# A change to a kernel

A Trainium2 kernel in raw Bass. Each change is traced through the code before it is run; then its result is given, and at the end why.

## The inputs

From the reference program:

~~~python
D_MODEL = 1024
BATCH = 1
SEQ = 256
DEPTH = 2
D_MIX = D_MODEL
HG_HEADS = 4
HG_DK = 64
HG_DV = 64
HG_QK = HG_HEADS * HG_DK
HG_W = HG_HEADS * HG_DV
GD_HEADS = 4
GD_DK = 128
GD_DV = 128
GD_QK = GD_HEADS * GD_DK
GD_W = GD_HEADS * GD_DV
RG_W = D_MIX - HG_W - GD_W
RG_BLOCKS = 4
RG_BD = RG_W // RG_BLOCKS
RG_C = 8.0
CONV_W = 4
D_FF = 2816
CHUNK = 64
EPS = 1e-6
SPLIT_SIZES = (HG_QK, HG_QK, HG_W, HG_W, GD_QK, GD_QK, GD_W, GD_W, GD_HEADS, GD_HEADS, RG_W, RG_W)
SPLIT_POINTS = tuple(int(p) for p in np.cumsum(SPLIT_SIZES)[:-1])
N_IN = int(sum(SPLIT_SIZES))
DEPTH_2 = 1
PLE_DIM = 256
RET_HEADS = 4
RET_QK_DIM = 256
RET_V_DIM = 512
RET_CHUNK = 128
RET_ROPE_BASE = 10000.0
DIL_GROUPS = ((128, 1), (512, 4), (2048, 16))
DIL_SLOTS = 8
DIL_HEAD_DIM = 64
DIL_BLOCK = 128
ROPE_THETA = 500000.0
ROPE_DIM = DIL_HEAD_DIM // 4
D_FF_2 = 4 * D_MODEL
RET_QK_W = RET_HEADS * RET_QK_DIM
RET_V_W = RET_HEADS * RET_V_DIM
DIL_HEADS = len(DIL_GROUPS) * DIL_SLOTS
def setup_inputs(seed=0):
    out = dict(first_inputs(seed))
    for name, value in second_inputs(seed + 1).items():
        if name != "x":
            out[name + "_2"] = value
    return out
def setup_inputs(seed=0):
    import zlib
    import numpy as np
    out = dict(_drawn_inputs(seed))
    spreads = {}
    factors = {'hg_norm_w': 4.696,
     'gd_norm_w': 3.373,
     'rg_br': 6.645,
     'rg_bi': 4.56,
     'norm_ffn2': 3.65,
     'b_gate_2': 8.0,
     'g_post_mix_2': 4.082,
     'g_pre_mlp_2': 12.963,
     'g_post_mlp_2': 19.656,
     'g_pre_ple_2': 33.549,
     'b_ple_gate_2': 64.0,
     'g_post_ple_2': 25.806}
    for name, (base, spread) in spreads.items():
        noise = np.random.default_rng([zlib.crc32(name.encode()), seed]).standard_normal(out[name].shape)
        drawn = base * np.exp(spread * noise) if base else spread * noise
        out[name] = jnp.asarray(drawn.astype(out[name].dtype))
    for name, factor in factors.items():
        out[name] = (out[name] * factor).astype(out[name].dtype)
    return out
~~~

## The kernel

This version passes the check below. Parts that the changes do not touch are left out, as marked.

~~~python
from contextlib import ExitStack
import numpy as np
import concourse.bass as bass
from concourse import mybir
ALU = mybir.AluOpType
ACT = mybir.ActivationFunctionType
AX = mybir.AxisListType
F32 = mybir.dt.float32
F32R = mybir.dt.float32r
I32 = mybir.dt.int32
P = 128
T = 256
NT = T // P
D = 1024
KD = D // P
DEPTH = 2
D_FF = 2816
PC = 256
PANEL = KD * PC
# ... lines 20 to 50 left out
def shape_constants():
# ... lines 52 to 77 left out
    for j in range(2):
        for window, dil in ((128, 1), (512, 4), (2048, 16)):
            dist = q + j * P - np.arange((j + 1) * P)[None, :]
            ok = (dist >= 0) & (dist % dil == 0) & (dist // dil <= window // dil)
            parts.append(np.where(ok, 0, -1e30))
    return c, decay.reshape(P, -1).astype(f), np.concatenate(parts, 1).astype(f)
def build(nc, ap, out, stop_at=None):
    ctx = ExitStack()
    with ctx:
        def sb(name, shape, dt=F32):
            return ctx.enter_context(nc.sbuf_tensor(name, shape, dt))
        sems = {}
        def sem(name):
            if name not in sems:
                sems[name] = ctx.enter_context(nc.semaphore(name))
            return sems[name]
# ... lines 94 to 101 stand in the diff
        u32 = sb("u32", [P, KD, T])
        sq = sb("sq", [P, KD, T])
        act_t = sb("act_t", [P, 2, 2 * T])
        hid = sb("hid", [P, 2, 2 * T])
        rstd = sb("rstd", [P, T])
        cols = sb("cols", [P, NCOL])
        cst = sb("cst", [P, NCONST])
        rg_w = sb("rg_w_sb", [P, DEPTH * 4 * P])
        gates_c = sb("gates_c", [8, T])
        small = sb("small", [P, 160])
        bias = sb("bias", [P, 2])
        one_row = sb("one_row", [P, P])
        arena = sb("arena", [P, 17450])
        acc = ctx.enter_context(nc.psum_tensor("acc", [P, KD * T], F32))
        colb = ctx.enter_context(nc.psum_tensor("colb", [P, 3, 2 * T], F32))
# ... lines 117 to 119 left out
        def tail(l):
            return [colb[:, (tail_c[l] + i) % 3, :] for i in (2, 0, 1)] + [aux[:, :]]
# ... lines 122 to 141 left out
        z = hid[:, :, :].rearrange("p a (b t) -> p (a b) t", t=T)
# ... lines 143 to 164 left out
        gt = [act_t[0:8, 0, 0:T], act_t[0:8, 0, T:2 * T], act_t[0:8, 1, 0:T], act_t[0:8, 1, T:2 * T]] + \
            [arena[0:8, A1 + T * i:A1 + T * i + T] for i in range(5)]
        de = sq[:, :, :].rearrange("p (s a) t -> p s (a t)", s=4)
        hg_scores = [colb[:, 0, :], colb[:, 1, :], colb[:, 2, :], aux[:, :]]
        hrs = act_t[:, 0, :]
# ... lines 170 to 188 left out
        dtok = arena[:, 9216:9216 + 8 * PC].rearrange("p (s j n) -> p s j n", s=2, j=NT)
# ... lines 190 to 192 left out
        ya = view(13568, KD, T)
        dmask = view(15616, 1, N_DIL)[:, 0, :]
        dcs = view(16768, 2, NT * DIL_HALF)
        dang = view(16800, 4, NT * DIL_HALF)
        drop = view(16864, 4, NT * 4 * DIL_HALF)[:, :, 0:NT * 4 * DIL_HALF]
        sga = view(0, KD, T)
        yb = view(2048, KD, T)
        gate_t = view(2048, KD, T)
        p32 = view(6144, 2, T)
        posc = small[:, 40:42]
        dmax = small[:, 48:64]
        drow = small[:, 64:80]
        drinv = small[:, 80:96]
# ... lines 206 to 234 stand in the diff
            schedule.append(("panel", r))
            return r
        def wide(w, c0, ready, dst):
            nonlocal n_col, n_act
            for half in range(2):
                get = (lambda kk, half=half: u_op(4 * half + kk))
                r = dict(p=len(panels), src=w[:, 4 * half:4 * half + 4, c0:c0 + 2 * PC], kt=KD // 2, nc=2 * PC, kind="W",
                         xop=get, ready=ready, half=half, c=n_col, by="act", dst=dst)
                panels.append(r)
                schedule.append(("panel", r))
            for m in range(NT):
                n_act += 1
                bank_users.append(("act", n_act))
                n_col += 1
            r["n"] = n_act
            return r
        def step(name, **more):
            schedule.append((name, dict(panel=len(panels), nx=count["x"], op=len(ops), **more)))
        def g_op(n_ops):
            def get(kk):
                return tuple(gained_chunk(t, n_ops, kk // 2)[:, kk % 2, :] for t in (op_hi, op_lo))
            return get
        def u_op(kk):
            return u_hi[:, kk, :], u_lo[:, kk, :]
        def fill(**more):
            count["fill"] += 1
            early[0] = EARLY
            early[1] = dict(n=count["fill"], panel=len(panels), ops=len(ops), **more)
# ... lines 263 to 272 left out
        def x_update(kind, **more):
            count["x"] += 1
            step("x_update", kind=kind, group=count["group"], **more)
            if kind in ("half", "whole"):
                acc_reader[0] = ("x_updated", 4 * count["x"])
            if kind == "post":
                count["normed"] += 1
                acc_reader[0] = ("acc_normed", count["normed"])
        def operand(src, ready):
            r = dict(r=len(ops), src=src, ready=ready)
            ops.append(r)
            return r
        def op_tiles(r):
            def get(kk):
                s = r["r"] % OP_SLOTS
                return op_hi[:, s, T * kk:T * kk + T], op_lo[:, s, T * kk:T * kk + T]
            return get
        def kpn(w):
            return w.rearrange("(k p) n -> p k n", p=P)
        def row_gemm_panel(w, i, r, first, last, base=None):
            if r is not None:
                ready = [("op_ready", r["r"] + 1)]
                r["panel"] = len(panels)
                get = op_tiles(r)
            else:
                ready = base[0]
                get = (lambda kk, i=i: base[1](2 * i + kk))
            if first and acc_reader[0]:
                ready = ready + [acc_reader[0]]
            panel(kpn(w)[:, 2 * i:2 * i + 2, :], 2, D, "row", get, ready, first=first, last=last)
            if last:
                count["group"] += 1
        def ffn(layer, gain, gate, up, down):
            f = pre_norm(gain, KD * layer)
# ... lines 307 to 313 stand in the diff
                if (layer, i, gain) == (0, 2, "norm_ffn1"):
# ... lines 315 to 321 stand in the diff
                    row_gemm_panel(down, i - 1, todo, i == 1, False)
                step("op_hi", r=r)
                todo = r
            step("op_lo", r=todo)
            row_gemm_panel(down, n - 1, todo, n == 1, True)
            x_update("half")
        def mixer(l):
            f = pre_norm("norm_mix", KD * l)
            w = kpn(ap["w_in"][l])
            ready = [("u_ready", 4 * f)]
            def cp(c0, n, kind, evac, by="act"):
                return panel(w[:, :, c0:c0 + n], KD, n, kind, u_op, ready, by=by, evac=evac)["n"]
            def y_operand(i, ready):
                r = operand(u32[:, 2 * i:2 * i + 2, :].rearrange("p a b -> p (a b)"), [ready])
# ... lines 336 to 338 left out
            def gd_panel(i):
                return cp(1024 + i * PC, PC, "A", ("copy", gd_in[:, 2 * i:2 * i + 2, 3:], 0))
            b = cp(RGX0, PC, "A", ("copy", rg_in[:, :, 3:], 0))
            e = gd_panel(0)
            for i in range(1, 6):
                n = gd_panel(i)
                if i == 1:
                    cp(GATES0, P, "A", ("copy", gt[0], 0, 8), by="dve")
# ... lines 347 to 355 left out
            d = cp(RGX0 + PC, PC, "A", ("gelu", rgate))
            step("gd_conv", l=l, i=5, evac=e)
            step("gd_ss", l=l)
            cp(256, PC, "A", ("sigmoid", hf))
            step("rg_gates", l=l)
            e = cp(0, PC, "A", ("silu", hq))
            step("spread", l=l)
            step("rg_scan", l=l, evac=d)
            cp(2560, PC, "A", ("silu", z[:, 0:2, :]))
            step("gd_scores", l=l)
            cp(768, PC, "A", ("silu", hgate))
# ... lines 367 to 371 left out
            e = cp(512, PC, "B", ("copy", hv, 0))
# ... lines 373 to 391 left out
            tail_c[l] = n_col
            ready = [("gd_orstd", 2 * l + 1)]
            e = cp(2560 + PC, PC, "A", ("silu", z[:, 2:4, :]))
# ... lines 395 to 409 left out
        def second_block():
# ... lines 411 to 415 left out
            w = kpn(ap["w_in_2"][0])
            ready = [("u_ready", 4 * f)]
            def cp(c0, kind, evac):
                return panel(w[:, :, c0:c0 + PC], KD, PC, kind, u_op, ready, by="act", evac=evac)["n"]
            step("ret_tables")
            for i in range(8):
                e = cp(i * PC, "A", ("copy", rqk[:, 2 * i:2 * i + 2, :], 0))
# ... lines 423 to 426 left out
            for i in range(4):
                e = wide(w, 2048 + 2 * i * PC, ready, rv[:, :, 2 * i * PC:2 * (i + 1) * PC])["n"]
            for i in range(8):
                e = cp(4096 + i * PC, "A", ("silu", rg[:, 2 * i:2 * i + 2, :]))
# ... lines 431 to 436 left out
            for h in range(RET_H):
# ... lines 438 to 445 left out
                for i in range(2):
# ... lines 447 to 449 left out
                    rs[h].append(r)
# ... lines 451 to 455 left out
            for i in range(6):
                r = wide(w, base + 2 * i * PC, ready, dtok[:, i % 2, :, :])
# ... lines 458 to 462 left out
            for i in range(3):
                e = wide(w, base + 3072 + 2 * i * PC, ready, av[:, :, 2 * i * PC:2 * (i + 1) * PC])["n"]
# ... lines 465 to 468 left out
            for i in range(4):
                r = panel(w[:, :, 10752 + i * PC:10752 + (i + 1) * PC], KD, PC, "A", u_op, [], by="act",
                          evac=("gate_bias", act_t[:, i % 2, :], "b_gate_2", 2 * i, i))
# ... lines 472 to 475 left out
            for i in range(2):
# ... lines 477 to 479 left out
                rs.append(r)
# ... lines 481 to 484 left out
            rs_dil = len(ops)
            rs = []
            for i in range(4):
                e = cp(11776 + i * PC, "A", ("gate_bias", sga[:, 2 * i:2 * i + 2, :], "b_gate_2", KD + 2 * i, None))
                step("mixed", i=i, evac=e, dil_op=rs_dil)
                r = operand(u32[:, 2 * i:2 * i + 2, :].rearrange("p a b -> p (a b)"), [("mixed_ready", i + 1)])
                step("op_hi", r=r)
                step("op_lo", r=r)
                rs.append(r)
            for i in range(4):
                row_gemm_panel(ap["w_o_2"][0], i, rs[i], i == 0, i == 3)
            n = norm_sum("acc")
            x_update("post", norm=n, gain="g_post_mix_2")
            if stop_at == "mix2":
                return
            step("load_p")
# ... lines 501 to 507 stand in the diff
                    step("op_hi", r=todo)
                    step("op_lo", r=todo)
                if i:
                    row_gemm_panel(ap["w_down_2"][0], i - 1, todo, i == 1, False)
                r = operand(hid[:, len(ops) % 2, :], [("hid_ready", i + 1)] + [("panel_used", len(panels) + 1)] * (i == 0))
                todo = r
                if i:
                    step("op_hi", r=r)
                    step("op_lo", r=r)
            row_gemm_panel(ap["w_down_2"][0], 15, todo, False, True)
# ... lines 518 to 526 left out
            for i in range(4):
                e = panel(kpn(ap["w_ple_gate_2"][0])[:, :, i * PC:(i + 1) * PC], KD, PC, "A", u_op,
                          [("u_ready", 4 * f)], by="act",
# ... lines 530 to 535 left out
        for i, (what, r) in enumerate(schedule):
            if what == "x_update":
# ... lines 538 to 541 left out
        def col_bank_free(eng, n):
            by, done = bank_users[n]
            eng.wait_ge(sem(f"{by}_evac"), done)
        def bank_done(eng, r, b):
            if b < 3:
                eng.wait_ge(sem("acc_bank"), 3 * (r["group"] - 1) + b + 1)
            else:
                eng.wait_ge(sem("panel_used"), r["panel"])
        def log1p(eng, link, o, e, s, q):
            link(eng.tensor_tensor(s, s, e, ALU.mult))
            link(eng.tensor_tensor(q, s, s, ALU.mult))
            link(eng.tensor_scalar(o, q, 2.0 / 17, 2.0 / 15, ALU.mult, ALU.add))
            for d in (13, 11, 9, 7, 5, 3, 1):
                link(eng.tensor_tensor(o, o, q, ALU.mult))
                link(eng.tensor_scalar(o, o, 2.0 / d, None, ALU.add))
            link(eng.tensor_tensor(o, o, s, ALU.mult))
        def angles(eng, link, ang, turns, o, part, shift_turns, shift):
            magic = 12582912.0
            tt, ts = eng.tensor_tensor, eng.tensor_scalar
            link(ts(turns, ang, 1.0 / (2 * np.pi), shift_turns, ALU.mult, ALU.add))
            link(ts(turns, turns, magic, None, ALU.add))
# ... lines 563 to 566 left out
            link(tt(o, o, ang, ALU.add))
            for c_ in (c2, c3):
                link(ts(part, turns, -c_, None, ALU.mult))
                link(tt(o, o, part, ALU.add))
            link(ts(o, o, shift, 3.1415925, ALU.add, ALU.min))
# ... lines 572 to 574 left out
        def _(sp):
# ... lines 576 to 579 left out
            for what, r in schedule:
                if what == "panel":
# ... lines 582 to 594 left out
        def _(pool):
# ... lines 596 to 605 left out
            def rg_scan(r):
# ... lines 607 to 612 left out
                link(ts(ra, rt, -1.0, 1.0, ALU.mult, ALU.add))
# ... lines 614 to 628 left out
            def rope(r):
                pool.wait_ge(sem("ret_sincos"), 1)
                pool.wait_ge(sem("act_evac"), r["evac"])
                s4, c4 = bc(csin, 1, 4), bc(ccos, 1, 4)
                a, b = sq[:, 0:4, :], sq[:, 4:8, :]
                for i in range(2):
# ... lines 635 to 641 left out
                    tt(x2, x2, a, ALU.add).then_inc(sem("roped"), 1)
# ... lines 643 to 657 left out
                   "load_p": load_p}
            for what, r in schedule:
                if what in run:
                    run[what](r)
        @block.tensor
        def _(pe):
            def mm(o, a, b, start=True, stop=True):
                return pe.matmul(o, a, b, start=start, stop=stop, skip_group_check=True)
            def gemm(r):
                p = r["p"]
                for name, v in r["ready"]:
# ... lines 669 to 675 stand in the diff
                wh = split_view(w_hi, r).rearrange("p (k n) -> p k n", k=r["kt"])
                wl = split_view(w_lo, r).rearrange("p (k n) -> p k n", k=r["kt"])
                if r["kind"] == "row":
                    order = [(kk, m) for kk in range(r["kt"]) for m in range(KD)]
                    if r["last"]:
                        order = [(kk, m) for b in range(4) for kk in range(r["kt"]) for m in (2 * b, 2 * b + 1)]
                    for kk, m in order:
                        xh, xl = r["xop"](kk)
                        o = acc[:, T * m:T * m + T]
                        m_ = slice(P * m, P * m + P)
                        mm(o, wh[:, kk, m_], xh, r["first"] and kk == 0 and m % 2 == 0, False)
                        mm(o, wh[:, kk, m_], xl, False, False)
                        last = mm(o, wl[:, kk, m_], xh, False, r["last"] and kk == r["kt"] - 1)
                        if r["last"] and kk == r["kt"] - 1 and m % 2 and m < KD - 1:
                            last.then_inc(sem("acc_bank"), 1)
                elif r["kind"] == "W":
                    for m in range(NT):
                        if r["half"] == 0:
                            col_bank_free(pe, r["c"] + m - 3)
                        o = colb[:, (r["c"] + m) % 3, :]
                        m_ = slice(P * m, P * m + P)
                        for kk in range(r["kt"]):
                            xh, xl = r["xop"](kk)
                            mm(o, xh[:, m_], wh[:, kk, :], r["half"] == 0 and kk == 0, False)
                            mm(o, xh[:, m_], wl[:, kk, :], False, False)
# ... lines 701 to 706 stand in the diff
                        for kk in range(r["kt"]):
                            xh, xl = r["xop"](kk)
                            if m == 0 and kk % 2 == 0 and r.get("gained"):
                                pe.wait_ge(sem("gained"), 4 * (r["gained"] - 1) + kk // 2 + 1)
                            if m == 0 and kk % 2 == 0 and u_ready:
                                pe.wait_ge(sem("u_ready"), u_ready - 3 + kk // 2)
                            m_ = slice(P * m, P * m + P)
                            if r["kind"] == "A":
                                trio = ((wh[:, kk, m_], xh), (wh[:, kk, m_], xl), (wl[:, kk, m_], xh))
                            else:
                                trio = ((xh[:, m_], wh[:, kk, :]), (xl[:, m_], wh[:, kk, :]), (xh[:, m_], wl[:, kk, :]))
                            for i, (a, b) in enumerate(trio):
                                last = mm(o, a, b, kk == 0 and i == 0, kk == r["kt"] - 1 and i == 2)
                last.then_inc(sem("panel_used"), 1)
            def norm_sum(r):
                if r["n"] == 1:
                    pe.wait_ge(sem("ones_set"), 1)
                for kk in range(KD):
                    if kk % 2 == 0:
                        pe.wait_ge(sem("sq_ready"), 4 * (r["n"] - 1) + kk // 2 + 1)
                    last = mm(aux[:, 0:T], ones, sq[:, kk, :], kk == 0, kk == KD - 1)
                last.then_inc(sem("norm_summed"), 1)
            def gd_ss(r):
                l = r["l"]
                pe.wait_ge(sem("gd_sq"), 4 * l + 4)
                for i in range(8):
                    last = mm(acc[:, T * i:T * i + T], ones, sq[:, i, :])
                last.then_inc(sem("gd_ss"), 1)
            def rg_gates(r):
# ... lines 736 to 740 left out
                for g in range(2):
                    for t in range(2):
                        w = rg_w[:, (l * 4 + g * 2 + t) * P:(l * 4 + g * 2 + t + 1) * P]
                        last = mm(bank[g][:, T * t:T * t + T], w, xc[:, t, :])
                last.then_inc(sem("rg_gates"), 1)
            def spread(r):
# ... lines 747 to 749 left out
                for i in range(8):
                    mm(acc[:, T * i:T * i + T], k("sel", P * i, P, 8), gates_c[:, :])
# ... lines 752 to 754 left out
            def gd_scores(r):
# ... lines 756 to 758 left out
                for j in range(NT):
                    for h in range(GD_H):
                        kj = qkv[:, 4 + h, P * j:P * j + P]
                        mm(bank[j][:, P * h:P * h + P], kj, kj)
                        last = mm(bank[2 + j][:, P * h:P * h + P], kj, qkv[:, h, P * j:P * j + P])
# ... lines 764 to 771 left out
            def gd_y(r):
                l, i = r["l"], r["i"]
                for j in range(NT):
                    pe.wait_ge(sem("gd_x"), 14 * l + 2 * i + j + 1)
                    for h in range(GD_H):
                        s = slice(P * h, P * h + P)
                        last = mm(bank[j][:, s], ntm[:, j, s], xi[:, j, s])
                    last.then_inc(sem("gd_y"), 1)
            def gd_z(r):
                l, i = r["l"], r["i"]
                for j in range(NT):
                    pe.wait_ge(sem("gd_y_copied"), 12 * l + 2 * (i - 1) + j + 1)
                    for h in range(GD_H):
                        s = slice(P * h, P * h + P)
                        if i < 6:
                            mm(bank[j][:, s], xt[:, j, s], yl[:, j, s])
                        last = mm(bank[2 + j][:, s], yl[:, j, s], xt[:, j, s])
                    last.then_inc(sem("gd_z"), 1)
            def hg_level(r):
                l, n = r["l"], r["n"]
                if n == 0:
                    pe.wait_ge(sem("act_evac"), r["evac"])
# ... lines 794 to 797 left out
                for par in range(2):
                    rows = slice(64 * par, 64 * par + 64)
                    b = hg_scores[2 * (n % 2) + par]
                    for ch in range(2):
                        if n == 0:
                            e = de[rows, 0, T * ch:T * ch + T]
                            last = mm(b[:, P * ch:P * ch + P], e[:, 0:P], e[:, P:T])
                            continue
                        for j in range(NT):
# ... lines 807 to 810 left out
                            last = mm(b[:, (2 * ch + j) * P:(2 * ch + j + 1) * P], a, q)
                last.then_inc(sem("hg_scores"), 1)
            def hg_out(r):
                l = r["l"]
                pe.wait_ge(sem("hg_copied"), 9 * l + 9)
                for par in range(2):
                    for ch in range(2):
                        h = 2 * ch + par
                        o = tail(l)[0][64 * par:64 * par + 64, T * ch:T * ch + T]
                        mm(o[:, 0:P], hv[:, 0, 64 * h:64 * h + 64], hat[:, par, 2 * ch, :])
                        mm(o[:, P:T], hv[:, 0, 64 * h:64 * h + 64], hax[:, par, P * ch:P * ch + P], True, False)
                        last = mm(o[:, P:T], hv[:, 1, 64 * h:64 * h + 64], hat[:, par, 2 * ch + 1, :], False, True)
# ... lines 823 to 832 left out
            def gd_chunks(r):
                l = r["l"]
                hs = [slice(P * h, P * h + P) for h in range(GD_H)]
                def new_values(j, b):
                    pe.wait_ge(sem("gd_r"), 2 * l + j + 1)
                    for h in range(GD_H):
                        last = mm(tail(l)[b][:, hs[h]], xt[:, j, hs[h]], rr[:, h, :])
# ... lines 840 to 842 left out
                mm(tail(l)[1], head_ones, sq[:, 0:2, :].rearrange("p a b -> p (a b)")).then_inc(sem("hg_sum"), 1)
                pe.wait_ge(sem("gd_vs"), l + 1)
                for h in range(GD_H):
                    last = mm(tail(l)[0][:, hs[h]], ktok[:, h, :], vs[:, h, :])
                last.then_inc(sem("gd_state"), 1)
                pe.wait_ge(sem("gd_state_copied"), l + 1)
                for h in range(GD_H):
                    last = mm(tail(l)[1][:, hs[h]], qkv[:, 4 + h, P:T], st[:, h, :])
# ... lines 851 to 853 left out
                for h in range(GD_H):
                    o = tail(l)[(2, 0)[h // 2]][:, T * (h % 2):T * (h % 2) + T]
                    mm(o[:, 0:P], vn[:, 0, hs[h]], sc[:, 0, hs[h]])
                    mm(o[:, P:T], vn[:, 1, hs[h]], sc[:, 1, hs[h]], True, False)
                    last = mm(o[:, P:T], st[:, h, :], eq[:, h, :], False, True)
                    if h % 2:
                        last.then_inc(sem("gd_o"), 1)
            def gd_norm(r):
                for i in range(2):
                    pe.wait_ge(sem("gd_osq"), 2 * r["l"] + i + 1)
                    for h in range(2 * i, 2 * i + 2):
                        last = mm(tail(r["l"])[(1, 3)[i]][:, T * (h % 2):T * (h % 2) + T], ones, sq[:, 4 + h, :])
                    last.then_inc(sem("gd_osum"), 1)
            def ret_scores(r):
                h = r["h"]
                if h == 0:
                    pe.wait_ge(sem("roped"), 2)
                    pe.wait_ge(sem("act_evac"), r["evac"])
                for s0, n, at in ((0, T, 0), (P, P, T)):
                    for i in range(2):
                        last = mm(aux[:, at:at + n], rqk[:, 8 + 2 * h + i, s0:s0 + P], rqk[:, 2 * h + i, s0:T], i == 0, i == 1)
                last.then_inc(sem("ret_scores"), 1)
            def ret_values(r):
# ... lines 877 to 881 left out
                for i in range(4):
                    o = colb[:, i // 2, T * (i % 2):T * (i % 2) + T]
                    e = slice(RET_V * h + P * i, RET_V * h + P * i + P)
                    mm(o, rv[:, 0, e], pr[:, 0:T], True, False)
                    last = mm(o[:, P:T], rv[:, 1, e], pr[:, T:T + P], False, True)
                last.then_inc(sem("ret_y"), 1)
            def ret_norm(r):
# ... lines 889 to 892 left out
                for i in range(4):
                    last = mm(colb[:, 2, 0:T], ones, sq[:, i, :], i == 0, i == 3)
                last.then_inc(sem("ret_sum"), 1)
            def dil_turn(r):
# ... lines 897 to 900 left out
                for j in range(NT):
                    d = dtok[:, i // 2 % 2, j, PC * (i % 2):PC * (i % 2) + PC]
# ... lines 903 to 905 left out
            def dil(r):
                pe.wait_ge(sem("dil_turn_copied"), 12)
                pe.wait_ge(sem("act_evac"), r["evac"])
                pe.wait_ge(sem("ya_ready"), 1)
                def scores(a):
                    rows = slice(64 * (a % 2), 64 * (a % 2) + 64)
                    if a:
                        pe.wait_ge(sem("dil_masked"), a)
                    for j in range(NT):
                        for g in range(DIL_G):
# ... lines 916 to 918 left out
                            last = mm(o, qt[rows, t, P * j:P * j + P], kt_[rows, t, 0:n])
                    last.then_inc(sem("dil_scores"), 1)
                def turn(a):
# ... lines 922 to 924 left out
                    for g in range(DIL_G):
                        for b, at in enumerate((P * g, 3 * P + T * g, 3 * P + T * g + P)):
                            i = 3 * g + b
                            last = pe.transpose(colb[:, i // 4, P * (i % 4):P * (i % 4) + P], ds_[a % 2][:, at:at + P], ident)
                    last.then_inc(sem("dil_p_turned"), 1)
                def values(a):
                    pe.wait_ge(sem("dil_pt"), a + 1)
                    for j in range(NT):
                        o = (bank[3] if j == 0 else aux)[:, 64 * a:64 * a + 64]
                        for g in range(DIL_G):
                            v = slice(64 * (8 * g + a), 64 * (8 * g + a) + 64)
                            for s in range(j + 1):
                                last = mm(o, dp[:, P * (3 * g + j + s):P * (3 * g + j + s + 1)], av[:, s, v],
# ... lines 938 to 952 left out
            run = {"panel": gemm, "norm_sum": norm_sum, "gd_ss": gd_ss, "rg_gates": rg_gates,
# ... lines 954 to 957 left out
            for what, r in schedule:
                if what in run:
                    run[what](r)
        @block.scalar
        def _(act):
# ... lines 963 to 967 left out
            def split_hi(r):
                p = r["p"]
                act.wait_ge(sem(f"raw_loaded{p % RAW_SLOTS}"), 16 * (p // RAW_SLOTS + 1))
                if p >= SPLIT_SLOTS:
                    act.wait_ge(sem("panel_used"), p - SPLIT_SLOTS + 1)
# ... lines 973 to 979 left out
            def act_t_free(n):
                if n >= 2:
                    name, v = ops[n - 2]["ready"][0]
                    act.wait_ge(sem(name), v)
            n_wide = [0]
            def wide_out(r):
# ... lines 986 to 990 left out
                for m in range(NT):
                    if m == 0:
                        act.wait_ge(sem("wide_first"), n_wide[0])
                    else:
                        act.wait_ge(sem("panel_used"), r["p"] + 1)
                    act.activation(r["dst"][:, m, :], colb[:, (r["c"] + m) % 3, :], ACT.Copy).then_inc(sem("act_evac"), 1)
            def panel(r):
                split_hi_to(r["p"] + 1)
                if r.get("scaled"):
                    fill(r["fill"], r["half"])
                    split_hi_to(r["p"] + 2)
                if r["kind"] == "W":
                    wide_out(r)
# ... lines 1004 to 1009 stand in the diff
                    act.wait_ge(sem("panel_used"), r["p"] + 1)
                src = colb[:, r["c"] % 3, :]
                src2 = src.rearrange("p (a b) -> p a b", b=T)
                what = r["evac"]
                if what[0] == "silu_h":
                    act_t_free(what[1])
                    ins = act.activation(act_t[:, what[1] % 2, :], src, ACT.Silu)
                elif what[0] == "relu":
                    act_t_free(what[1])
                    ins = act.activation(act_t[:, what[1] % 2, :], src, ACT.Relu)
                elif what[0] == "gate_bias":
                    if what[4] is not None and what[4] >= 2:
                        act.wait_ge(sem("ya_gated"), what[4] - 1)
                    for m in range(2):
                        dst = what[1] if len(what[1].shape) == 3 else what[1].rearrange("p (a b) -> p a b", b=T)
                        ins = act.activation(dst[:, m, :], src2[:, m, :], ACT.Sigmoid, bias=c(what[2], what[3] + m))
                else:
                    fn = {"copy": ACT.Copy, "gelu": ACT.Gelu_apprx_tanh, "sigmoid": ACT.Sigmoid, "silu": ACT.Silu}[what[0]]
                    ins = act.activation(what[1], src2, fn)
                ins.then_inc(sem("act_evac"), 1)
# ... lines 1030 to 1032 left out
            def norm_sum(r):
                for b in range(4):
                    s = slice(2 * b, 2 * b + 2)
# ... lines 1036 to 1041 left out
                    elif r["src"] == "acc":
# ... lines 1043 to 1048 left out
                    if r["src"] == "x" and r["next"] == "fill":
                        act.wait_ge(sem("xg_ready"), 4 * r["fill"] + b + 1)
                        if b == 3:
                            act.wait_ge(sem("panel_used"), r["panel"])
                        act.activation(gained_chunk(op_hi, r["op"], b), u32[:, s, :], ACT.Copy).then_inc(sem("g_hi_ready"), 1)
                if r["next"] == "fill":
                    split_hi_to(r["panel"] + (r["n"] > 1))
                act.wait_ge(sem("norm_summed"), r["n"])
                rstd_from(rstd[:, :], aux[:, 0:T], 1.0 / D).then_inc(sem("rstd_ready"), 1)
            def fill(r, half):
                for i in (2 * half, 2 * half + 1):
                    act.wait_ge(sem("u32_ready"), 4 * (r["n"] - 1) + i + 1)
                    act.activation(u_hi[:, 2 * i:2 * i + 2, :], u32[:, 2 * i:2 * i + 2, :], ACT.Copy)\
                        .then_inc(sem("u_hi_ready"), 1)
            def op_hi_(r):
                r = r["r"]
                for name, v in r["ready"]:
                    act.wait_ge(sem(name), v)
                if r["r"] >= OP_SLOTS:
                    act.wait_ge(sem("panel_used"), ops[r["r"] - OP_SLOTS]["panel"] + 1)
# ... lines 1069 to 1071 left out
                act.activation(op_hi[:, r["r"] % OP_SLOTS, :], src, ACT.Copy).then_inc(sem("op_hi_ready"), 1)
# ... lines 1073 to 1083 left out
            def gd_conv(r):
                l, i = r["l"], r["i"]
                act.wait_ge(sem("gd_conv"), 2 * (6 * l + i + 1))
                s = slice(2 * i, 2 * i + 2)
                act.activation(qkv[:, s, :], qkv[:, s, :], ACT.Silu).then_inc(sem("gd_silu"), 1)
# ... lines 1089 to 1150 left out
            def gd_norm(r):
                l = r["l"]
                for i in range(2):
                    s = slice(2 * i, 2 * i + 2)
# ... lines 1155 to 1165 left out
            def ret_values(r):
                h = r["h"]
                act.wait_ge(sem("ret_y"), h + 1)
                if h >= 2:
                    act.wait_ge(sem("op_ready"), r["op"] - 2)
                link(act.activation(ry[h % 2].rearrange("p a b -> p (a b)"), colb[:, 0:2, :].rearrange("p a b -> p (a b)"), ACT.Copy))
                act.activation(sq[:, 0:4, :], ry[h % 2], ACT.Square).then_inc(sem("ret_sq"), 1)
            def ret_norm(r):
# ... lines 1174 to 1177 left out
                rstd_from(rstd[:, :], colb[:, 2, 0:T], 1.0 / RET_V).then_inc(sem("ret_r_ready"), 1)
# ... lines 1179 to 1186 left out
            def dil(r):
                for a in range(DIL_S):
# ... lines 1189 to 1199 left out
                    act.activation(dp, colb[:, :, :].rearrange("p a b -> p (a b)")[:, 0:9 * P], ACT.Copy)\
                        .then_inc(sem("dil_pt"), 1)
            run = {"panel": panel, "norm_sum": norm_sum, "op_hi": op_hi_, "setup": setup, "gate_rows": gate_rows,
# ... lines 1203 to 1206 left out
            for what, r in schedule:
                if what in AHEAD + ("gate_rows", "gd_conv", "rg_gates", "gd_chunks"):
                    split_hi_to(r["panel"] + 1)
                if what in run:
                    run[what](r)
        @block.vector
        def _(dve):
# ... lines 1214 to 1216 left out
                ins.then_inc(sem("dve_chain"), 1)
                dve.wait_ge(sem("dve_chain"), chain[0])
            normed = [0]
            tt, ts, stt = dve.tensor_tensor, dve.tensor_scalar, dve.scalar_tensor_tensor
            def split_lo(r):
                p = r["p"]
                dve.wait_ge(sem("w_hi_ready"), p + 1)
                tt(split_view(w_lo, r), raw[:, p % RAW_SLOTS, 0:r["kt"] * r["nc"]],
                   split_view(w_hi, r).bitcast(F32), ALU.subtract).then_inc(sem("w_lo_ready"), 1)
            n_lo = [0]
            def split_lo_to(p):
# ... lines 1228 to 1238 stand in the diff
                    dve.wait_ge(sem("rstd_ready"), r["norm"])
                if r.get("scaled") or r["by"] == "dve":
                    dve.wait_ge(sem("panel_used"), r["p"] + 1)
                if r.get("scaled"):
                    s = src[:, 0:T * max(r["nc"] // P, 1)].rearrange("p (a t) -> p a t", t=T)
                    tt(s, s, bc(rstd[:, :], 1, r["nc"] // P), ALU.mult).then_inc(sem("scaled"), 1)
                    split_lo_to(r["p"] + 2)
                if r["by"] != "dve":
                    return
                if r.get("scaled"):
                    dve.wait_ge(sem("scaled"), r["scaled"])
                what = r["evac"]
                if what[0] == "h":
                    n = what[1]
                    dve.wait_ge(sem("act_evac"), what[2])
                    if n >= 2:
                        dve.wait_ge(sem("op_hi_ready"), n - 1)
                        dve.wait_ge(sem("op_ready"), n - 1)
                    tt(hid[:, n % 2, :], act_t[:, n % 2, :], src, ALU.mult).then_inc(sem("dve_evac"), 1)
                else:
                    dve.tensor_copy(what[1], src[0:what[3], 0:T]).then_inc(sem("dve_evac"), 1)
                    dve.wait_ge(sem("dve_evac"), r["n"])
            def relu2(r):
                dve.wait_ge(sem("act_evac"), r["evac"])
                n = r["r"]
                dve.wait_ge(sem("op_hi_ready"), n - 1)
                dve.wait_ge(sem("op_ready"), n - 1)
                tt(hid[:, n % 2, :], act_t[:, n % 2, :], act_t[:, n % 2, :], ALU.mult).then_inc(sem("hid_ready"), 1)
            def op_lo_(r):
                r = r["r"]
                dve.wait_ge(sem("op_hi_ready"), r["r"] + 1)
# ... lines 1270 to 1273 left out
                tt(op_lo[:, s, :], src, op_hi[:, s, :].bitcast(F32), ALU.subtract).then_inc(sem("op_ready"), 1)
# ... lines 1275 to 1278 left out
            def g_lo_(r, b):
                dve.wait_ge(sem("g_hi_ready"), 4 * (r["n"] - 1) + b + 1)
                s = slice(2 * b, 2 * b + 2)
# ... lines 1282 to 1294 left out
            def fill(r, half):
                dve.wait_ge(sem("rstd_ready"), r["norm"])
                dve.wait_ge(sem("panel_used"), r["panel"])
                for i in range(2 * half, 2 * half + 3):
                    if i < 2 * half + 2:
                        s = slice(2 * i, 2 * i + 2)
                        tt(u32[:, s, :], u32[:, s, :], bc(rstd[:, :], 1, 2), ALU.mult).then_inc(sem("u32_ready"), 1)
                    if i > 2 * half:
                        dve.wait_ge(sem("u_hi_ready"), 4 * (r["n"] - 1) + i)
                        s = slice(2 * i - 2, 2 * i)
                        tt(u_lo[:, s, :], u32[:, s, :], u_hi[:, s, :].bitcast(F32), ALU.subtract).then_inc(sem("u_ready"), 1)
            update = [None]
            def x_update(r):
                def chunk(b):
                    s = slice(2 * b, 2 * b + 2)
                    if r["kind"] in ("half", "whole"):
                        bank_done(dve, r, b)
                        ins = stt(x[:, s, :], bank[b].rearrange("p (a t) -> p a t", t=T),
                                  0.5 if r["kind"] == "half" else 1.0, x[:, s, :], ALU.mult, ALU.add)
                    elif r["kind"] == "final":
                        for i in (2 * b, 2 * b + 1):
                            ins = stt(x[:, i, :], x[:, i, :], c("norm_final", i), rstd[:, :], ALU.mult, ALU.mult)
                    else:
                        ins = tt(x[:, s, :], x[:, s, :], u32[:, s, :], ALU.add)
                    ins.then_inc(sem("x_updated"), 1)
                    dve.wait_ge(sem("x_updated"), 4 * (r["nx"] - 1) + b + 1)
                if r["kind"] not in ("half", "whole"):
                    dve.wait_ge(sem("rstd_ready"), r["norm"])
                if r["kind"] in ("post", "post_gated"):
                    for i in range(KD):
                        src = acc[:, T * i:T * i + T] if r["kind"] == "post" else gate_t[:, i, :]
                        ins = stt(u32[:, i, :], src, c(r["gain"], i), rstd[:, :], ALU.mult, ALU.mult)
                    if r["kind"] == "post":
# ... lines 1328 to 1344 left out
            def setup_rest(r):
                dve.wait_ge(sem("setup_e"), 1)
                ts(neg_a, small[0:8, 34:36], -1.0, None, ALU.mult)
                link(ts(small[:, 132:136], small[:, 36:40], 2.0, None, ALU.add))
# ... lines 1349 to 1351 left out
                link(tt(sp4, small[:, 120:124], small[:, 124:128], ALU.add))
                link(ts(sp4, sp4, 4.0, None, ALU.mult))
                e0, e1 = small[:, 112:114], small[:, 114:116]
                link(tt(small[:, 116:118], e0, e1, ALU.add))
# ... lines 1356 to 1359 left out
                link(tt(e1, e0, e1, ALU.add))
                link(tt(lbv[:, 2:4], e1, e0, ALU.subtract))
                link(ts(omlb, lbv, -1.0, 1.0, ALU.mult, ALU.add))
            def gate_rows(r):
# ... lines 1364 to 1367 left out
                ts(g[2], g[0], c("dt_rows", l, 1, 8), None, ALU.add).then_inc(sem("gates_z"), 1)
            def gate_rcp(r):
                dve.wait_ge(sem("gates_e"), r["l"] + 1)
                link(ts(gt[8], gt[4], 2.0, None, ALU.add))
                dve.reciprocal(gt[6], gt[8]).then_inc(sem("gates_rcp"), 1)
            def gate_cum(r):
# ... lines 1374 to 1377 left out
                link(stt(g[5], g[2], 0.0, g[5], ALU.max, ALU.add))
                link(ts(g[5], g[5], neg_a[:, l:l + 1], None, ALU.mult))
                for j in range(NT):
                    s = slice(P * j, P * j + P)
                    ins = dve.tensor_tensor_scan(g[6][:, s], one_row[0:8, :], g[5][:, s], 0.0, ALU.mult, ALU.add)
                link(ins)
                link(ts(g[7], g[6], k("sel_g", 0, 1, 8), None, ALU.mult))
                stt(gates_c[:, :], g[1], k("sel_beta", 0, 1, 8), g[7], ALU.mult, ALU.add).then_inc(sem("gates_ready"), 1)
# ... lines 1386 to 1410 left out
            def rg_conv(r):
                l = r["l"]
                dve.wait_ge(sem("act_evac"), r["evac"])
                conv("rg_xc", xc, rg_in, lambda tap, t: c("rg_conv_w", 8 * l + 2 * tap + t), lambda t: c("rg_conv_b", 2 * l + t))
            def gd_conv(r):
                l, i = r["l"], r["i"]
                dve.wait_ge(sem("act_evac"), r["evac"])
# ... lines 1418 to 1429 left out
            def rg_end(r):
# ... lines 1431 to 1435 left out
                dve.wait_ge(sem("act_evac"), r["evac"])
# ... lines 1437 to 1470 left out
            def hg_prep(r):
                l = r["l"]
                dve.wait_ge(sem("act_evac"), r["evac"])
# ... lines 1474 to 1553 left out
            def gd_out(r):
                l = r["l"]
                for i in range(2):
                    s = slice(2 * i, 2 * i + 2)
                    if i:
                        dve.wait_ge(sem("act_evac"), r["evac"])
# ... lines 1560 to 1577 left out
            def ya_(r):
                dve.wait_ge(sem("panel_used"), r["panel"])
                dve.tensor_copy(ya.rearrange("p a b -> p (a b)"), acc[:, :]).then_inc(sem("ya_ready"), 1)
                dve.wait_ge(sem("ya_ready"), 1)
            def dil_rope(r):
                i = r["i"]
                dve.wait_ge(sem("dil_sincos"), 1)
                dve.wait_ge(sem("act_evac"), r["evac"])
# ... lines 1586 to 1626 left out
            def gate_ya(r):
                i = r["i"]
                dve.wait_ge(sem("act_evac"), r["evac"])
                s = ya[:, 2 * i:2 * i + 2, :].rearrange("p a b -> p (a b)")
                tt(s, s, act_t[:, i % 2, :], ALU.mult).then_inc(sem("ya_gated"), 1)
            def yb_(r):
                dve.wait_ge(sem("panel_used"), r["panel"])
# ... lines 1634 to 1636 left out
            def mixed(r):
                i = r["i"]
                s = slice(2 * i, 2 * i + 2)
                dve.wait_ge(sem("act_evac"), r["evac"])
# ... lines 1641 to 1643 left out
                if i < 2:
                    dve.wait_ge(sem("op_hi_ready"), r["dil_op"])
                    dve.wait_ge(sem("op_ready"), r["dil_op"])
                tt(u32[:, s, :], yb[:, s, :], ya[:, s, :], ALU.add).then_inc(sem("mixed_ready"), 1)
            def ple(r):
                dve.wait_ge(sem("act_evac"), r["evac"])
                dve.wait_ge(sem("panel_used"), r["panel"])
# ... lines 1651 to 1709 left out
~~~

## The check

Each version is built for the chip and then run in the instruction-level simulator with its race detector on. The run must end, and the outputs must be finite and agree with the reference within bounds. A version can fail by a data race, a semaphore race, a deadlock, NaN or inf, wrong values, a read of memory that it has not written, or a refusal by the build. The simulator fills memory that was never written with NaN and refuses most reads of bytes that still belong to an earlier tile.

## Change 1, to the kernel above

~~~diff
--- before.py
+++ after.py
@@ -94,8 +94,8 @@
         raw = sb("raw", [P, RAW_SLOTS, PANEL])
         w_hi = sb("w_hi", [P, SPLIT_SLOTS, PANEL], F32R)
         w_lo = sb("w_lo", [P, SPLIT_SLOTS, PANEL], F32R)
-        u_hi = sb("u_hi", [P, KD, T], F32R)
-        u_lo = sb("u_lo", [P, KD, T], F32R)
+        u_hl = sb("u_hl", [P, 2, KD, T], F32R)
+        u_hi, u_lo = u_hl[:, 0, :, :], u_hl[:, 1, :, :]
         op_hi = sb("op_hi", [P, OP_SLOTS, 2 * T], F32R)
         op_lo = sb("op_lo", [P, OP_SLOTS, 2 * T], F32R)
         x = sb("x", [P, KD, T])
@@ -206,29 +206,35 @@
         dneg = small[:, 96:112]
         schedule, panels, ops = [], [], []
         bank_users = []
-        n_col = n_act = n_dve = n_row = 0
+        n_col = n_act = n_dve = n_row = n_sum = 0
         count = {"norm": 0, "fill": 0, "x": 0, "normed": 0, "group": 0}
         early = [0, None]
         n_scaled = [0]
         acc_reader = [None]
         def panel(src, kt, ncols, kind, xop, ready, **more):
-            nonlocal n_col, n_act, n_dve, n_row
+            nonlocal n_col, n_act, n_dve, n_row, n_sum
             r = dict(p=len(panels), src=src, kt=kt, nc=ncols, kind=kind, xop=xop, ready=ready, **more)
             if kind != "row" and early[0]:
+                r["kind"] = "A"
                 n_scaled[0] += 1
                 r.update(xop=g_op(early[1]["ops"]), ready=[], gained=count["fill"] if early[0] == EARLY else None, scaled=n_scaled[0],
                          norm=count["norm"], fill=early[1], half=EARLY - early[0])
                 early[0] -= 1
             if kind != "row":
                 r["c"] = n_col
-                n_col += 1
+                n_col += 2 if r["kind"] == "S" else 1
                 if r["by"] == "act":
                     n_act += 1
                     r["n"] = n_act
                 else:
                     n_dve += 1
                     r["n"] = n_dve
-                bank_users.append((r["by"], r["n"]))
+                if r["kind"] == "S":
+                    r["sum"] = n_sum
+                    bank_users.extend([("sum", n_sum + 1), ("sum", n_sum + 2)])
+                    n_sum += 2
+                else:
+                    bank_users.append((r["by"], r["n"]))
             else:
                 n_row += 1
             panels.append(r)
@@ -307,7 +313,7 @@
             n = D_FF // PC
             todo = None
             for i in range(n):
-                g = panel(kpn(gate)[:, :, i * PC:(i + 1) * PC], KD, PC, "A", u_op, [("u_ready", 4 * f)],
+                g = panel(kpn(gate)[:, :, i * PC:(i + 1) * PC], KD, PC, "S", u_op, [("u_ready", 4 * f)],
                           by="act", evac=("silu_h", len(ops)))
                 if (layer, i, gain) == (0, 1, "norm_ffn1"):
                     step("setup")
@@ -315,7 +321,7 @@
                     step("setup_rest")
                 if i:
                     step("op_lo", r=todo)
-                u = panel(kpn(up)[:, :, i * PC:(i + 1) * PC], KD, PC, "A", u_op, [], by="dve",
+                u = panel(kpn(up)[:, :, i * PC:(i + 1) * PC], KD, PC, "S", u_op, [], by="dve",
                           evac=("h", len(ops), g["n"]))
                 r = operand(hid[:, len(ops) % 2, :], [("dve_evac", u["n"])])
                 if i:
@@ -501,7 +507,7 @@
             f = pre_norm("g_pre_mlp_2", 0)
             todo = None
             for i in range(16):
-                panel(kpn(ap["w_up_2"][0])[:, :, i * PC:(i + 1) * PC], KD, PC, "A", u_op,
+                panel(kpn(ap["w_up_2"][0])[:, :, i * PC:(i + 1) * PC], KD, PC, "S", u_op,
                       [("u_ready", 4 * f)], by="act", evac=("relu", len(ops)))
                 step("relu2", r=len(ops), evac=n_act)
                 if i == 1:
@@ -669,7 +675,7 @@
                     if name != "u_ready":
                         pe.wait_ge(sem(name), v)
                 u_ready = dict(r["ready"]).get("u_ready")
-                if r["kind"] not in ("row", "W") and r["c"] >= 3:
+                if r["kind"] in ("A", "B") and r["c"] >= 3:
                     col_bank_free(pe, r["c"] - 3)
                 pe.wait_ge(sem("w_hi_ready"), p + 1)
                 pe.wait_ge(sem("w_lo_ready"), p + 1)
@@ -701,6 +707,18 @@
                             last = mm(o, xl[:, m_], wh[:, kk, :], False, r["half"] == 1 and kk == r["kt"] - 1)
                         if r["half"] == 1 and m == 0:
                             last.then_inc(sem("wide_first"), 1)
+                elif r["kind"] == "S":
+                    for m in range(2):
+                        col_bank_free(pe, r["c"] + m - 3)
+                        o = colb[:, (r["c"] + m) % 3, :]
+                        m_ = slice(P * m, P * m + P)
+                        for kk in range(KD):
+                            if m == 0 and kk % 2 == 0 and u_ready:
+                                pe.wait_ge(sem("u_ready"), u_ready - 3 + kk // 2)
+                            mm(o.rearrange("p (a t) -> p a t", t=T), wh[:, kk, m_], u_hl[:, :, kk, :], kk == 0, False)
+                            last = mm(o[:, 0:T], wl[:, kk, m_], u_hi[:, kk, :], False, kk == KD - 1)
+                        if m == 0:
+                            last.then_inc(sem("first_tile"), 1)
                 else:
                     for m in range(max(r["nc"] // P, 1)):
                         o = colb[:, r["c"] % 3, T * m:T * m + T]
@@ -1004,6 +1022,11 @@
                     return
                 if r["kind"] == "row" or r["by"] != "act":
                     return
+                if r["kind"] == "S":
+                    act.wait_ge(sem("sum_evac"), r["sum"] + 2)
+                    t = act_t[:, r["evac"][1] % 2, :]
+                    act.activation(t, t, ACT.Silu if r["evac"][0] == "silu_h" else ACT.Relu).then_inc(sem("act_evac"), 1)
+                    return
                 if r.get("scaled"):
                     act.wait_ge(sem("scaled"), r["scaled"])
                 else:
@@ -1228,11 +1251,37 @@
                 while n_lo[0] <= min(p, n_panels - 1):
                     split_lo(panels[n_lo[0]])
                     n_lo[0] += 1
+            n_first = [0]
+            def add_parts(r):
+                what, n = r["evac"], r["evac"][1]
+                up = what[0] == "h"
+                if n >= 2 and up:
+                    dve.wait_ge(sem("op_hi_ready"), n - 1)
+                    dve.wait_ge(sem("op_ready"), n - 1)
+                elif n >= 2:
+                    name, v = ops[n - 2]["ready"][0]
+                    dve.wait_ge(sem(name), v)
+                t = (hid if up else act_t)[:, n % 2, :]
+                n_first[0] += 1
+                for m in range(2):
+                    if m == 0:
+                        dve.wait_ge(sem("first_tile"), n_first[0])
+                    else:
+                        dve.wait_ge(sem("panel_used"), r["p"] + 1)
+                    o = colb[:, (r["c"] + m) % 3, :]
+                    dve.tensor_reduce(t[:, T * m:T * m + T], o.rearrange("p (a t) -> p t a", t=T), AX.X, ALU.add).then_inc(sem("sum_evac"), 1)
+                if up:
+                    dve.wait_ge(sem("sum_evac"), r["sum"] + 2)
+                    dve.wait_ge(sem("act_evac"), what[2])
+                    tt(t, act_t[:, n % 2, :], t, ALU.mult).then_inc(sem("dve_evac"), 1)
             def panel(r):
                 split_lo_to(r["p"] + 1)
                 if r.get("scaled"):
                     fill(r["fill"], r["half"])
                 if r["kind"] in ("row", "W"):
+                    return
+                if r["kind"] == "S":
+                    add_parts(r)
                     return
                 src = colb[:, r["c"] % 3, :]
                 if r.get("scaled"):
~~~

### Trace

1. The diff, hunk by hunk.
 - Allocation: `u_hi` and `u_lo` become views of one tile `u_hl` [P, 2, KD, T], F32R.
 - Scheduler: `n_sum` is added; a panel taken while `early[0]` is nonzero is forced to kind "A"; kind "S" takes two `n_col` slots and two `bank_users` entries named "sum".
 - FFN gate, FFN up and `w_up_2` panels change from "A" to "S".
 - PE guard: `r["kind"] not in ("row", "W") and r["c"] >= 3` becomes `r["kind"] in ("A", "B") and r["c"] >= 3`.
 - PE body for "S": two banks of `colb`, a 512-column matmul on both halves of `u_hl`, a 256-column one for `w_lo`, semaphore `first_tile`.
 - ACT: "S" waits for `sum_evac` and applies Silu or Relu in place on `act_t`.
 - DVE: `add_parts` reduces each bank into `act_t` or `hid`, increments `sum_evac`, and for up panels multiplies.

2. Tile size. Two tiles of KD*T*4 = 8192 bytes per partition become one of 16384. Space does not change. `u_hi[:, kk, :]` is then [P, T] at kk*T, and `u_lo` lies 2048 elements further. ACT and DVE writes in `fill` go through these names, so both halves of `u_hl[:, :, kk, :]` have a writer. Closed.

3. Operand legality for "S". The moving operand `u_hl[:, :, kk, :]` is [P, 2, 256], 512 columns, and the output is `colb[:, bank, :]` with 512 fp32, 2048 bytes: exactly one bank, the limit that the Trainium skill gives in "PSUM — Partial Sum Buffer". The stationary operand `wh[:, kk, m_]` is 128 columns. The DVE reduce reads one PSUM tensor and writes fp32 to SBUF. Nothing here is forbidden.

4. Accumulation. For one m the start flag is set only at kk == 0 on the 512-column matmul, which clears the bank and overwrites all 512 columns. `mm(o[:, 0:T], wl..., u_hi..., False, ...)` then adds to columns 0..255. Columns 0..255 hold wh*xh + wl*xh and 256..511 hold wh*xl. The reduce over `a` gives the same three terms as the old trio. The arithmetic is right.

5. Which panels are "S" at the start? The first FFN opens with `pre_norm`, whose body is not fully printed. `fill` sets `early[0] = EARLY`. Scaled panels get `half=EARLY - early[0]`, and the fills use `for i in (2 * half, 2 * half + 1)` over four chunks, so half can only be 0 or 1 and EARLY is 2. Thus gate 0 gets kind "A", c = 0; up 0 gets kind "A", c = 1. `bank_users` holds entries 0 = ("act", 1) and 1 = ("dve", 1), `n_col` = 2. Gate 1 (i = 1) keeps kind "S", c = 2, with entries 2 and 3 = ("sum", 1), ("sum", 2); `n_col` = 4. Up 1: c = 4, entries 4 and 5 = ("sum", 3), ("sum", 4). List indices and column counts agree.

6. PE on gate 0 and up 0. The guard is false for c = 0 and 1, as before. The old body runs, and ACT and DVE take the old scaled path: ACT evacuates gate 0 into `act_t` and DVE writes `hid` from up 0. Nothing new is met.

7. PE on gate 1, c = 2. Question: what does its bank wait ask for? The guarded call is skipped for "S", and the new body runs `col_bank_free(pe, r["c"] + m - 3)` with no test on c. At m = 0 the argument is 2 + 0 - 3 = -1. `by, done = bank_users[n]` with n = -1 is legal Python and returns the last entry of the list. The schedule is complete before the engine blocks are traced: PE loops `for what, r in schedule` over a finished list. So the wait is for the last column panel of the whole kernel.

8. What is that entry? The last printed column panels are the four `w_ple_gate_2` panels in `second_block`, `by="act"`. Some neighbouring lines are left out, but whatever stands there comes after all FFN and mixer panels, and its entry is that panel's own evacuation. PE would wait for `act_evac` at its final count. ACT reaches that count only after waiting `panel_used` or a sum for panels that PE issues later on the same queue. At this point `act_evac` is 1, from gate 0.

9. Could an unseen `pre_norm` path avoid this? If the first norm did not go through `fill`, gate 0 itself would be "S" with c = 0, giving indices -3 and -2, which also name the end of the list. Columns 0, 1 and 2 are always consumed by the first FFN, since `gain == "norm_ffn1"` at layer 0 hosts `setup`, and some "S" panel starts with c below 3. The "W" branch has the same unguarded form but is only reached in `second_block`, with large c. It does not close the question.

10. The other engines at that moment. DVE in `add_parts` for gate 1 waits `first_tile` at 1, which only PE's blocked panel can raise. ACT waits `sum_evac` at 2. ACT and DVE may split a few panels ahead, but `panel_used` stops them. No engine can free PE.

11. Remaining places, briefly. A middle trip, up 1: c = 4, m = 0 would wait entry 1 = ("dve", 1), m = 1 entry 2 = ("sum", 1); these are right. `act_t` reuse for n = 2: DVE waits on `ops[0]["ready"][0]`, the `dve_evac` of the multiply that read the slot. `hid` reuse waits `op_hi_ready` and `op_ready` at n - 1. For up panels the second reduce is followed by the `sum_evac` wait before the product. ACT's in-place Silu waits both sums. The relu panels of kind "S" use n = len(ops) and wait for `hid_ready` of operand n - 2, whose multiply read `act_t`. No race shows in these lines.

12. Forecast. The operands, arithmetic and buffer reuse hold up. The negative index at the first "S" panel is certain on every schedule and is met before any later part of the kernel runs: PE should wait for the kernel's own last evacuation and everything stops behind it.

Verdict before the run: it deadlocks (chance of passing: 3 in 100).

### Result

The version deadlocked.

~~~text
DeadlockException: Deadlock detected!
simulate(): machine quiescent with 33 timeline(s) still parked — deadlock:
  core 0 I-1221: parked on SemWait { wait: SyncWait { sync_type: semaphore, id: 126, ant_name: Some("act_evac"), wait_mode: sem_ge_imm, wait_value: Some(142), wait_reg: None }, receive_overhead_ns: 12 }
  core 0 I-14606: parked on SemWait { wait: SyncWait { sync_type: semaphore, id: 139, ant_name: Some("sum_evac"), wait_mode: sem_ge_imm, wait_value: Some(2), wait_reg: None }, receive_overhead_ns: 8 }
  core 0 I-16644: parked on SemWait { wait: SyncWait { sync_type: semaphore, id: 137, ant_name: Some("first_tile"), wait_mode: sem_ge_imm, wait_value: Some(1), wait_reg: None }, receive_overhead_ns: 7 }
[cut]
~~~

## Trying a fix

Steps 7, 8 and 10 found it: `act_evac` at 142 is PE's wait through index -1, `sum_evac` at 2 is ACT's, `first_tile` at 1 is DVE's; the rest is cut. Guarding `col_bank_free` covers both the "S" and "W" callers: a negative index names no earlier user.

~~~diff
--- before.py
+++ after.py
@@ -547,6 +547,7 @@
             return t[:, r["p"] % SPLIT_SLOTS, 0:r["kt"] * r["nc"]]
         def col_bank_free(eng, n):
-            by, done = bank_users[n]
-            eng.wait_ge(sem(f"{by}_evac"), done)
+            if n >= 0:
+                by, done = bank_users[n]
+                eng.wait_ge(sem(f"{by}_evac"), done)
         def bank_done(eng, r, b):
             if b < 3:
~~~

Gate 1 has c = 2: its first tile takes fresh bank 2 without a wait, and its second asks for entry 0, ("act", 1), which gate 0 supplies. Every index from zero up keeps its wait. The remaining risk is a second fault: the doubled columns shift the bank rotation under later phases that use fixed `colb` banks, and their guards are partly left out. The printed waits look sound, so a pass is likely. Chance of passing: 83 in 100.

The patched version passed the check.

The pass confirms that -1 was the index at fault and that the shifted bank rotation breaks nothing in the simulator; the patched version was not run on a chip. The patch cures the fault: it drops a wait with no earlier user to name and adds no order. It gives up no part of the change. The cover for "W" had no failing case, since its columns are large.

## Why change 1 failed

A look-back index has to name an earlier user of the same bank. The rule that decides the case comes from the code: Python reads a negative index from the end of the list, and PE issues its panels in program order, so the wait falls on work behind itself. Before the change, `r["c"] >= 3` in `gemm` kept the first three columns from calling `col_bank_free`.

The count in the message can be checked: 44 FFN gates, 28 evacuations in the mixers and 70 in `second_block` add up to it. The calls of `ffn` are left out, so the 44 takes two per layer with 11 gates each.

A chip would hang too: the Trainium skill, in "Debugging Trainium Hangs", lists an unsatisfiable semaphore wait as a usual cause (not run).

The trace in hindsight. The forecast before the run was right, and steps 7, 8 and 10 decided it. Step 5 inferred `EARLY` = 2 from `half` because the value is not printed, and step 8 guessed that an ACT entry stands last. The recounted total of ACT evacuations settles both: with c = 0, as step 9 supposed, the index would have been -3 and the value a smaller one.

The patched version settles for the simulator that the arithmetic and slot reuse of steps 4 and 11 hold. The trace named no second fault, and none showed.

To carry over. When a new panel kind leaves a guard such as `r["c"] >= 3` and computes its own look-back index, evaluate that index for the first panels: a negative one silently selects the end of a Python list and turns into a wait on the future.
